# A change to a kernel

A Trainium2 kernel in raw Bass. Each change is traced through the code before it is run; then its result is given, and at the end why.

## The inputs

From the reference program:

~~~python
D_MODEL = 1024
BATCH = 1
SEQ = 256
DEPTH = 2
N_MIXERS = 3
D_PLE = 256
NORM_EPS = 1e-6
Q_BLOCK = 128
NEG_INF = -1e30
MLA_HEADS = 16
MLA_Q_RANK = 384
MLA_KV_RANK = 256
MLA_NOPE = 64
MLA_ROPE = 32
MLA_V = 64
ROPE_THETA = 10000.0
DIL_PATTERNS = ((128, 1), (512, 4), (2048, 16))
DIL_GROUPS = len(DIL_PATTERNS)
DIL_HEADS = 16
DIL_HEAD_DIM = 64
REL_BUCKETS = 32
REL_MAX_DIST = 2048
FOX_HEADS = 16
FOX_HEAD_DIM = 64
D_FF = -(-8 * D_MODEL // (3 * 256)) * 256
GRID_W = 64
CTX_LEN = 256
EPS = 1e-6
NEG_INF_2 = -1e30
DA_HEADS = 4
DA_HEAD_DIM = 64
DA_QK_WIDTH = DA_HEADS * 2 * DA_HEAD_DIM
DA_V_WIDTH = DA_HEADS * 2 * DA_HEAD_DIM
ROPE_AXIS = DA_HEAD_DIM // 2
ROPE_HALF = ROPE_AXIS // 2
SG_CHUNK = 128
SG_GROUPS = 4
SG_WIDTH = 512
SG_GROUP_DIM = SG_WIDTH // SG_GROUPS
NA_HEADS = 8
NA_HEAD_DIM = 64
NA_WIDTH = NA_HEADS * NA_HEAD_DIM
NA_ROWS_MAX = 8
NA_COLS = 16
N_BRANCH = 3
BRANCH_WIDTH = 512
OFF_KA = 0
OFF_VA = OFF_KA + DA_QK_WIDTH
OFF_KC = OFF_VA + DA_V_WIDTH
def setup_inputs(seed=0):
    out = dict(first_inputs(seed))
    for name, value in second_inputs(seed + 1).items():
        if name != "x":
            out[name + "_2"] = value
    return out
def setup_inputs(seed=0):
    import zlib
    import numpy as np
    out = dict(_drawn_inputs(seed))
    spreads = {}
    factors = {'b_ada_2': 4.078,
     'g_norm_mix_2': 8.0,
     'g_norm_ffn_2': 8.0,
     'da_lambda_2': 8.0,
     'da_subln_g_2': 8.0,
     'sg_ln_g_2': 8.0,
     'sg_ln_b_2': 8.0,
     'sg_b_2': 8.0,
     'na_rpb_2': 8.0,
     'moe_b_group_2': 8.0,
     'moe_b_router_2': 8.0,
     'g_final_2': 2.823}
    for name, (base, spread) in spreads.items():
        noise = np.random.default_rng([zlib.crc32(name.encode()), seed]).standard_normal(out[name].shape)
        drawn = base * np.exp(spread * noise) if base else spread * noise
        out[name] = jnp.asarray(drawn.astype(out[name].dtype))
    for name, factor in factors.items():
        out[name] = (out[name] * factor).astype(out[name].dtype)
    return out
~~~

## The kernel

This version passes the check below. Parts that the changes do not touch are left out, as marked.

~~~python
import math
from contextlib import ExitStack
import numpy as np
import concourse.bass as bass
from concourse import mybir
F32 = mybir.dt.float32
F32R = mybir.dt.float32r
I32 = mybir.dt.int32
U32 = mybir.dt.uint32
ALU = mybir.AluOpType
ACT = mybir.ActivationFunctionType
X = mybir.AxisListType.X
P = 128
D = 1024
# ... lines 15 to 17 left out
CT = 256 // P
# ... lines 19 to 22 left out
MLA_H, MLA_QR, MLA_KVR, NOPE, ROT, MLA_V = 16, 384, 256, 64, 32, 64
# ... lines 24 to 36 left out
CAP = 64
MAX_TILES = LT + CT
# ... lines 39 to 41 left out
E_RING = 12
E_EXTRA = 2
EG = 4
N_EG = NE // EG
# ... lines 46 to 49 left out
C_IDENT, C_FLIP, C_CAUSAL, C_NAMASK, C_UPPER = 0, 128, 256, 512, 576
# ... lines 51 to 68 left out
    ar = (t // GRID_W).astype(np.float32)[:, None] * inv
# ... lines 70 to 96 left out
    def next(self, sem, by=1):
# ... lines 98 to 102 left out
    def __init__(self, w, k_tiles, chunks, tiles, split=False):
        self.w, self.k_tiles, self.chunks, self.tiles, self.split = w, k_tiles, chunks, tiles, split
# ... lines 105 to 108 left out
def build_program(nc, I, out):
    ctx = ExitStack()
    with ctx:
        def sb(name, cols, dt=F32, rows=P):
            return ctx.enter_context(nc.sbuf_tensor(name, [rows, cols], dt))
        def sb_twin(name, cols):
            base = -(-nc.sbuf_base // 32) * 32
            t = sb(name, cols)
            return t, nc.alloc_sbuf_tensor_at(name + "_r", [P, cols], F32R, offset=base)
        def sem(name):
            return ctx.enter_context(nc.semaphore(name))
        ring, ring_r = sb_twin("weight_ring", RING * KG * BANK)
        spare, highs = sb_twin("weights_high", 2 * KG * BANK)
        H = sb("hidden", MAX_TILES * D)
        XT, XT_r = sb_twin("x_transposed", KD * MAX_TILES * P)
        Y, Y_r = sb_twin("tokens_out", MAX_TILES * D)
        A, A_r = sb_twin("arena", 18432)
        GT, GT_r = sb_twin("gates", 4 * D)
        C = sb("constants", C_END)
        V = sb("vectors", V_END)
        hs = sb("scaled_rows", 2 * D)
        brow = sb("broadcast_row", D)
        small = sb("small", 256)
# ... lines 132 to 141 left out
        ps = [pair[i // 2][:, i % 2 * BANK:(i % 2 + 1) * BANK] for i in range(8)]
# ... lines 143 to 153 left out
        ident = C[:, C_IDENT:C_IDENT + P]
# ... lines 155 to 164 left out
        def xT(kt, t, tiles=MAX_TILES):
# ... lines 166 to 171 left out
        def ar(a, n):
            return A[:, a:a + n]
# ... lines 174 to 191 left out
        w_in = [sem(f"weights_arrived_{i}") for i in range(E_RING + E_EXTRA)]
# ... lines 193 to 197 left out
        tr_ready, tr_used = sem("transpose_ready"), sem("transpose_used")
# ... lines 199 to 205 left out
        dve_step, act_step, pool_step = sem("vector_step"), sem("scalar_step"), sem("pool_step")
# ... lines 207 to 214 left out
        dil_out, dil_out_used = sem("dil_out_ready"), sem("dil_out_used")
        na_bias_in = [sem(f"na_bias_in_{i}") for i in range(4)]
        na_bias_ready = sem("na_bias_masked")
        na_scores, na_max, na_exp = sem("na_scores_ready"), sem("na_max_ready"), sem("na_exp_ready")
# ... lines 219 to 224 stand in the diff
        gu_ready, esig_ready, hd_ready = sem("expert_gate_up"), sem("expert_sigmoid"), sem("expert_hidden")
        hT_ready, hTs_ready = sem("expert_hiddenT"), sem("expert_hiddenT_copied")
        d_ready, y_ready = sem("expert_down"), sem("expert_y_copied")
        route_ready = sem("route_ready")
        zero_out = sem("zero_out")
        zeros_made, x_in = sem("zeros_made"), [sem(f"x_in_{t}") for t in range(LT)]
# ... lines 231 to 238 stand in the diff
        scratch_out = sem("scratch_out")
        gates_in, ada_bias_in = sem("gates_in"), sem("ada_bias_in")
        low_saved, low_back = sem("x_low_saved"), sem("x_low_back")
# ... lines 242 to 257 left out
        all_tiles = [LT + CT, LT]
        g_kv = [Gemm(I["w_in_2"][i], KD, columns(0, OFF_QA), MAX_TILES, split=True) for i in range(DEPTH)]
        g_qz = [Gemm(I["w_in_2"][i], KD, [columns(OFF_QA, OFF_GATE)[n] for n in (3, 2, 0, 1)], all_tiles[i], split=True)
                for i in range(DEPTH)]
        g_gate = [[Gemm(I["w_in_2"][i], KD, columns(OFF_GATE + b * D + n * BANK, OFF_GATE + b * D + (n + 1) * BANK),
                        all_tiles[i], split=True) for n in range(2) for b in range(3)] for i in range(DEPTH)]
# ... lines 264 to 384 left out
        KAT, QAT, KCT, QCT, VA, VC, U, VV, YC = (2048 * n for n in range(9))
        YA = VV
        YT = KAT
# ... lines 388 to 391 left out
        E_XG, E_MARK, XTOK, RT = 0, 4096, 6144, 10240
        E_SUM, E_SG, E_HD, E_Y, E_HT, IOTA = RT, RT + 1024, RT + 1536, RT + 2048, RT + 3072, RT + 3584
        ROWS, OVER_ROWS = 8, 72
# ... lines 395 to 426 left out
        def mla_units():
# ... lines 428 to 431 left out
            for h in range(MLA_H):
                for t in range(LT):
# ... lines 434 to 436 left out
                    values = [kv[:, k, h, NOPE:NOPE + MLA_V] for k in range(t + 1)]
# ... lines 438 to 471 left out
        vc = ar(VC, 2048).rearrange("p (t h e) -> p t h e", t=4, h=8)
        def diff_units(layer):
            units = []
            for h in range(4):
                for t in range(all_tiles[layer]):
                    k0 = 0 if t < LT else LT * P
                    n = MAX_TILES * P - k0
                    maps = [[(m * BANK, n, qaT[64 * m:64 * m + 64, h, t * P:(t + 1) * P],
                              kaT[64 * m:64 * m + 64, h, k0:], None, None)] for m in range(2)]
                    values = [va[:, k, h, :] for k in range(k0 // P, MAX_TILES)]
                    units.append(Unit(maps, n, 1.0, values, P,
                                      ar(YA + t * 512, 512)[:, h * P:(h + 1) * P], kind="diff", head=h, tile=t))
            return place(units, False)
        def na_steps(layer):
            return [(j, t) for j in range(NA_H // 2) for t in range(all_tiles[layer])]
# ... lines 487 to 495 left out
            return Y[:, a:a + BANK]
        def na_pT(n, m):
            a = 2048 + n % 2 * 2 * BANK + m * BANK
# ... lines 499 to 504 stand in the diff
            return pair[2] if wide(units) else ps[4 + u % 2]
        def held(units):
            return 4 if all(len(unit.maps) == 1 and unit.n_keys <= BANK for unit in units) else 2
# ... lines 508 to 517 left out
        def counted(engine, value):
            if not isinstance(value, int):
                value = engine.snap(value)
                engine.wait_ge(const_in, 48)
            return value
        block = ctx.enter_context(nc.Block())
        @block.sync
        def _(sp):
# ... lines 526 to 528 left out
            def take_slot(c):
# ... lines 530 to 536 left out
                elif slots[c] in (12, 13):
                    sp.wait_ge(route_x, 2 * sum(all_tiles[:layer_now[0] + 1]))
                elif slots[c] >= 10:
                    sp.wait_ge(logits_ready, sum(all_tiles[:layer_now[0] + 1]))
            def stream(g, n):
                col, width = g.chunks[n]
                for i, (k0, kn) in enumerate(g.groups):
# ... lines 544 to 547 left out
                    sp.dma_start(dst, src).then_inc(w_in[slots[c]], 16)
# ... lines 549 to 579 left out
            def load_gate_up(layer, e, c):
                for w, name in enumerate(("moe_w_gate_2", "moe_w_up_2")):
                    for half in range(2):
                        take_slot(c)
                        src = I[name][layer].rearrange("e (p g k) n -> e g p k n", p=P, k=KG)
                        sp.dma_start(slot(c, KG, BANK), src[e, half]).then_inc(w_in[slots[c]], 16)
                        c += 1
                return c
            def load_down(layer, e, c):
                for half in range(2):
                    take_slot(c)
                    src = I["moe_w_down_2"][layer].rearrange("e (p g k) n -> e g p k n", p=P, k=2)
                    sp.dma_start(slot(c, 2, D), src[e, half]).then_inc(w_in[slots[c]], 16)
                    c += 1
                return c
            def experts(layer):
# ... lines 596 to 623 left out
                with sp.If(some > 0):
                    sp.wait_ge(d_ready, (layer + 1) * NE)
                    with sp.Fori(0, n_over) as j:
                        e = sp.value_load(route_i[0:1, bass.ds(j + 1, 1)], min_val=0, max_val=NE - 1)
                        for n, name in enumerate(("moe_w_gate_2", "moe_w_up_2")):
                            src = I[name][layer].rearrange("e (p g k) n -> e g p k n", p=P, k=KG)
                            for half in range(2):
                                sp.dma_start(ring_slot(2 * n + half),
                                             src[bass.ds(e, 1), half][0]).then_inc(over["w_in"], 16)
                        src = I["moe_w_down_2"][layer].rearrange("e (p g k) n -> e g p k n", p=P, k=2)
                        for half in range(2):
                            sp.dma_start(over_down(half),
                                         src[bass.ds(e, 1), half][0]).then_inc(over["w_in"], 16)
                        sp.wait_ge(over["down"], counted(sp, j + 1))
# ... lines 638 to 660 left out
        def _(pe):
            seen, made = Tally(), Tally()
            chunk = [0]
            def next_chunk():
                c = chunk[0]
                pe.wait_ge(w_in[slots[c]], 16 * turns[c])
                chunk[0] += 1
                return c
            def acc_bank():
                n = made.next(acc_ready)
                if n in in_upper:
                    pe.wait_ge(tr_used, made.now(tr_ready))
# ... lines 673 to 677 left out
            def tr_bank():
                n = made.next(tr_ready) - 1
                if n >= 4:
                    pe.wait_ge(tr_used, n - 3)
                return ps[4 + n % 4]
            def copied():
                pe.wait_ge(tr_used, made.now(tr_ready))
# ... lines 685 to 703 left out
            def first_chunk(g, lhs, turned, inside=None):
# ... lines 705 to 709 left out
                for t in dict.fromkeys(t for t, _ in turned):
                    for i, (k0, kn) in enumerate(g.groups):
                        pe.wait_ge(high_ready, split + i + 1)
                        pe.wait_ge(tr_used, turned[t, k0 // 4])
# ... lines 714 to 810 left out
            def turn_rows(tiles, k_tiles=KD, src=rows, order=None, between=None):
                turned = {}
# ... lines 813 to 840 left out
            def attention(units):
                base = {s.name: made.now(s) for s in (s_ready, pT_ready, o_ready)}
                n_held = held(units)
                pe.wait_ge(acc_used, made.now(acc_ready))
                pe.wait_ge(tr_used, made.now(tr_ready))
                def scores(u):
                    unit = units[u]
                    if u >= n_held:
                        pe.wait_ge(exp_ready, base[s_ready.name] + u - n_held + 1)
# ... lines 850 to 857 left out
                def values(u):
                    unit = units[u]
                    pe.wait_ge(pTs_ready, base[pT_ready.name] + u + 1)
                    if u >= 2:
                        pe.wait_ge(o_used, base[o_ready.name] + u - 1)
                    src = unit.pT
                    for k, v in enumerate(unit.values):
                        last = nc.tensor.matmul(ps[6 + u % 2][:, 0:unit.width], src[:, k * P:(k + 1) * P], v,
                                                start=k == 0, stop=k == len(unit.values) - 1)
                    last.then_inc(o_ready, 1)
                    made.next(o_ready)
                def turn_probs(u):
                    unit = units[u]
                    pe.wait_ge(exp_ready, base[s_ready.name] + u + 1)
# ... lines 872 to 874 left out
                    if u >= places:
                        pe.wait_ge(pTs_ready, base[pT_ready.name] + u - places + 1)
# ... lines 877 to 884 left out
                for u in range(len(units)):
# ... lines 886 to 891 left out
                    if u >= 1 and not first:
                        values(u - 1)
                values(len(units) - 1)
                pe.wait_ge(o_used, made.now(o_ready))
            def neighbourhood(layer):
                steps, base = na_steps(layer), na_before(layer)
                def scores(n):
                    j, t = steps[n]
                    k0, nk = na_keys(t)
                    if n >= 2:
                        done = na_max if steps[n - 2][1] < LT else na_exp
                        pe.wait_ge(done, 2 * (base + n - 2) + 2)
                    for m in range(2):
                        last = nc.tensor.matmul(ps[n % 2 * 2 + m][:, 0:nk * P],
                                                qcT[64 * m:64 * m + 64, j, t * P:(t + 1) * P],
                                                kcT[64 * m:64 * m + 64, j, k0 * P:(k0 + nk) * P], start=True, stop=True)
                    last.then_inc(na_scores, 1)
                def turn(n, m):
                    pe.wait_ge(na_exp, 2 * (base + n) + m + 1)
                    if base + n > 0:
                        pe.wait_ge(na_copied[m], base + n)
                    for k in range(na_keys(steps[n][1])[1]):
                        last = nc.tensor.transpose(ps[4 + m][:, k * P:(k + 1) * P], na_probs(n, m)[:, k * P:(k + 1) * P],
                                                   ident)
                    last.then_inc(na_turned[m], 1)
                def values(n):
                    j, t = steps[n]
# ... lines 919 to 930 stand in the diff
                for n in range(len(steps)):
                    turn(n, 0)
# ... lines 933 to 939 stand in the diff
                pe.wait_ge(tr_used, made.now(tr_ready))
                def scores(j, t, groups=(0, 1, 2)):
                    if j > 0:
                        pe.wait_ge(dil_max, 4 * (j - 1) + (2 if t else 4))
# ... lines 944 to 951 left out
                def turn_left(j, i):
# ... lines 953 to 955 left out
                    for k in range(4 if i < 2 else 3):
                        last = nc.tensor.transpose(ps[6][:, k * P:(k + 1) * P],
                                                   dil_probs(j, i)[:, k * P:(k + 1) * P], ident)
# ... lines 959 to 968 left out
                def values(j, i):
                    t, m = PAIR_UNITS[i]
                    pe.wait_ge(dil_copied["left"], 4 * j + i + 1)
                    if i == 0:
                        pe.wait_ge(dil_copied["right"], 2 * j + 2)
                    blocks = [(g, k) for g in range(DIL_G) for k in range(t + 1)]
                    for n, (g, k) in enumerate(blocks):
                        last = nc.tensor.matmul(dil_out_place(i), dil_pT(i)[:, n * P:(n + 1) * P],
                                                dvv[:, k, g, 2 * j + m, :], start=n == 0, stop=n == len(blocks) - 1)
                    last.then_inc(dil_out, 1)
# ... lines 979 to 1001 left out
            def experts(layer):
                tiles = all_tiles[layer]
                pe.wait_ge(acc_used, made.now(acc_ready))
                pe.wait_ge(tr_used, made.now(tr_ready))
# ... lines 1006 to 1015 left out
                def dispatch(g, j):
# ... lines 1017 to 1019 left out
                    for kt in (2 * j, 2 * j + 1):
                        for t in range(tiles):
                            if kt == 0:
                                pe.wait_ge(spread_ready, N_EG * sum(all_tiles[:layer]) + g * tiles + t + 1)
# ... lines 1024 to 1026 left out
                def halves(bank, kt):
                    return bank[kt % 2 * CAP:(kt % 2 + 1) * CAP, :]
                def gate_up(e, m):
                    if m == 0:
                        pe.wait_ge(xg_ready, b + (e // EG + 1) * EG)
                        if e >= 1:
                            pe.wait_ge(summed, b + e)
# ... lines 1034 to 1043 left out
                def down(e):
# ... lines 1045 to 1074 left out
                with pe.If(some > 0):
                    with pe.Fori(0, n_over) as j:
                        pe.wait_ge(over["marked"], counted(pe, j + 1))
# ... lines 1078 to 1081 left out
                        last.then_inc(over["xT"], 1)
                        pe.wait_ge(over["xT_copied"], j + 1)
                        pe.wait_ge(over["w_in"], 96 * j + 96)
# ... lines 1085 to 1089 left out
                        last.then_inc(over["gate_up"], 1)
                        pe.wait_ge(over["hidden"], counted(pe, j + 1))
                        turn(ps[5], 0).then_inc(over["hiddenT"], 1)
                        pe.wait_ge(over["hiddenT_copied"], j + 1)
# ... lines 1094 to 1101 left out
                        last.then_inc(over["down"], 1)
                        pe.wait_ge(over["y_copied"], j + 1)
# ... lines 1104 to 1115 left out
            def turn_kv(n, done):
                if n == 0:
# ... lines 1118 to 1120 left out
                    nc.tensor.transpose(bank[:, 0:DEPTH * 6 * KD], gate_rows[0:DEPTH * 6 * KD, 0:P],
                                        ident[0:DEPTH * 6 * KD, 0:DEPTH * 6 * KD]).then_inc(tr_ready, 1)
# ... lines 1123 to 1132 left out
            def close_block(i, g_o):
                opening, mid, ff = ada[("mla_o", "dil_o")[i]], ada[f"mid{i}"], ada[f"ff{i}"]
                turned = turn_rows(LT, src=y_tile)
# ... lines 1136 to 1138 left out
                turned = turn_rows(LT)
# ... lines 1140 to 1150 left out
                turned = turn_rows(LT, src=h_tile)
# ... lines 1152 to 1157 left out
            turned = turn_rows(LT)
# ... lines 1159 to 1161 left out
            for i in range(DEPTH):
# ... lines 1163 to 1168 left out
                turned = turn_rows(MAX_TILES, order=entry_order[i], between=ada["entry"][1] if i == 0 else None)
                entry_turned.append(turned)
                product(g_kv[i], x_early, turn_chunk(g_kv[i], lambda n: n in (0, 2)), turned)
# ... lines 1172 to 1184 left out
                branch_turned = []
                def turn_branch():
                    for t in range(tiles):
                        transposes([ar(BRANCH[len(branch_turned)] + t * 512 + j * P, P) for j in range(4)])
                    branch_turned.append(made.now(tr_ready))
                def first_branch():
                    pe.wait_ge(src_ready, seen.next(src_ready))
                    turn_branch()
                gate_ahead(g_gate[i][0], x_late, i, first_branch)
                for n in range(6):
# ... lines 1195 to 1203 stand in the diff
                product(g_out[i], x_late, turned=turned)
                turned = {}
                route_turned.append(turned)
                def turn_back(t):
                    pe.wait_ge(route_x, seen.next(route_x, 2))
                    for g in range(2):
                        transposes([xT(4 * g + j, t) for j in range(4)])
# ... lines 1211 to 1213 left out
                    for kt in range(KD):
                        last = nc.tensor.matmul(ps[t][0:36, 0:P], router_w[:, kt * 36:(kt + 1) * 36], xT(kt, t),
                                                start=kt == 0, stop=kt == KD - 1)
                    last.then_inc(logits_ready, 1)
                for t in range(tiles):
                    pe.wait_ge(src_ready, seen.next(src_ready))
                    for k in range(0, KD, 4):
                        transposes([rows(t)[:, j * P:(j + 1) * P] for j in range(k, k + 4)])
                        turned[t, k // 4] = made.now(tr_ready)
# ... lines 1223 to 1244 left out
        def _(act):
            seen, made = Tally(), Tally()
            steps = [0]
            u_base = [0]
            def link(ins):
                steps[0] += 1
                ins.then_inc(act_step, 1)
                act.wait_ge(act_step, steps[0])
# ... lines 1253 to 1260 left out
            def high_parts(g, n, only=None):
                for i, (k0, kn) in enumerate(g.groups):
# ... lines 1263 to 1265 left out
                    act.wait_ge(w_in[slots[c]], 16 * turns[c])
                    if high_free[s]:
                        act.wait_ge(*high_free[s])
                    nc.scalar.activation(high(s, kn, width), slot(c, kn, width), ACT.Copy).then_inc(high_ready, 1)
# ... lines 1270 to 1272 left out
            def ada_copy(p):
                act.wait_ge(acc_ready, ada_number[p])
                act.wait_ge(acc_used, ada_number[p] - 1)
                nc.scalar.activation(ada_row(p), acc_place(ada_number[p]), ACT.Copy).then_inc(acc_used, 1)
            def attention(units):
                base = u_base[0]
                def copy_probs(u):
                    unit = units[u]
                    act.wait_ge(pT_ready, base + u + 1)
                    if u >= 2:
                        act.wait_ge(o_ready, base + u - 1)
                    n = len(unit.values) * P
                    nc.scalar.activation(unit.pT[:, 0:n], turned_probs(units, u)[:, 0:n],
                                         ACT.Copy).then_inc(pTs_ready, 1)
                for u, unit in enumerate(units):
                    act.wait_ge(max_ready, base + u + 1)
                    if u >= held(units):
                        act.wait_ge(pT_ready, base + u - held(units) + 1)
# ... lines 1291 to 1296 left out
                    last.then_inc(exp_ready, 1)
                    if u >= 1:
                        copy_probs(u - 1)
                copy_probs(len(units) - 1)
# ... lines 1301 to 1306 stand in the diff
                        act.wait_ge(na_max, 2 * (base + n) + m + 1)
                        if n >= 2:
                            act.wait_ge(na_turned[m], base + n - 1)
                        probs, c = na_probs(n, m)[:, 0:width], na_stat(n) + m
                        src = probs if t < LT else ps[n % 2 * 2 + m][:, 0:width]
                        nc.scalar.activation(probs, src, ACT.Exp, bias=small[:, 64 + c:65 + c], scale=-1.0,
                                             accum_out=small[:, 80 + c:81 + c]).then_inc(na_exp, 1)
                    act.wait_ge(na_turned[0], base + n + 1)
# ... lines 1315 to 1320 stand in the diff
                    probs, c = dil_probs(j, i), dil_stat(j, i)
                    nc.scalar.activation(probs, probs, ACT.Exp, bias=small[:, 64 + c:65 + c], scale=-1.0,
                                         accum_out=small[:, 80 + c:81 + c]).then_inc(dil_exp, 1)
                def left(j, i):
# ... lines 1325 to 1328 left out
                    nc.scalar.activation(dil_pT(i)[:, 0:n], ps[6][:, 0:n], ACT.Copy).then_inc(dil_copied["left"], 1)
# ... lines 1330 to 1421 left out
            def weigh(t):
                act.wait_ge(gather_in[t], seen.next(gather_in[t], 32))
                y = ar(YG + 2 * t * D, D)
                nc.scalar.activation(y, y, ACT.Copy, scale=route[:, t:t + 1]).then_inc(weighed, 1)
# ... lines 1426 to 1463 left out
            def expert_rows(layer, g, j):
# ... lines 1465 to 1469 left out
                nc.scalar.activation(A[:, a:a + BANK], pair_bank(n), ACT.Copy).then_inc(xg_ready, 1)
            def expert_halves(layer, e):
# ... lines 1472 to 1477 left out
                nc.scalar.activation(A[own(e), E_SUM:E_SUM + 2 * BANK], pair[0][other(e), :],
                                     ACT.Copy).then_inc(halves_ready, 1)
            def expert_sigmoid(layer, e):
                act.wait_ge(summed, layer * NE + e + 1)
                nc.scalar.activation(A[own(e), E_SG:E_SG + BANK], A[own(e), E_SUM:E_SUM + BANK],
                                     ACT.Sigmoid).then_inc(esig_ready, 1)
            def expert_y(layer, e):
# ... lines 1485 to 1488 left out
                nc.scalar.activation(A[own(e), E_Y:E_Y + D], pair[1][other(e), :], ACT.Copy).then_inc(y_half, 1)
# ... lines 1490 to 1496 left out
            for layer in range(DEPTH):
# ... lines 1498 to 1554 left out
                with act.If(some > 0):
                    for n in range(2):
                        act.wait_ge(ys_out[n], 16 * (layer + 1) * NE // 2)
                    with act.Fori(0, n_over) as j:
                        act.wait_ge(over["gate_up"], j + 1)
                        nc.scalar.activation(A[own(0), E_SUM:E_SUM + 2 * BANK], pair[0][other(0), :],
                                             ACT.Copy).then_inc(over["halves"], 1)
                        act.wait_ge(over["summed"], j + 1)
                        nc.scalar.activation(A[own(0), E_SG:E_SG + BANK], A[own(0), E_SUM:E_SUM + BANK],
                                             ACT.Sigmoid).then_inc(over["sigmoid"], 1)
                        act.wait_ge(over["down"], j + 1)
                        nc.scalar.activation(A[own(0), E_Y:E_Y + D], pair[1][other(0), :],
                                             ACT.Copy).then_inc(over["y_half"], 1)
                        act.wait_ge(over["y_out"], counted(act, 16 * j + 16))
# ... lines 1569 to 1575 left out
        def _(pool):
# ... lines 1577 to 1651 left out
            for layer in range(DEPTH):
# ... lines 1653 to 1692 left out
                base = na_before(layer)
                for k in range(4, len(biased)):
                    pool.wait_ge(na_max, 2 * (base + biased[k - 4]) + 2)
# ... lines 1696 to 1698 left out
                pool.wait_ge(na_out, base + len(na_steps(layer)))
                nc.gpsimd.dma_start(A_r[:, XL:XL + KD * MAX_TILES * P], low_dram).then_inc(low_back, 16)
# ... lines 1701 to 1728 left out
                with pool.If(some > 0):
                    with pool.Fori(0, n_over) as j:
                        pool.wait_ge(over["y_copied"], counted(pool, j + 1))
                        nc.gpsimd.dma_start(ys_dram[bass.ds(j * CAP + NE * CAP, CAP), :],
                                            A[0:CAP, E_Y:E_Y + D]).then_inc(over["y_out"], 16)
                        pool.wait_ge(over["y_out"], counted(pool, 16 * j + 16))
# ... lines 1735 to 1742 left out
        def _(dve):
            seen, made = Tally(), Tally()
            tt, ts, stt = nc.vector.tensor_tensor, nc.vector.tensor_scalar, nc.vector.scalar_tensor_tensor
            copy, red = nc.vector.tensor_copy, nc.vector.tensor_reduce
            def v(ins, signal=dve_step):
                ins.then_inc(signal, 1)
                dve.wait_ge(signal, made.next(signal))
            def started(ins):
                ins.then_inc(dve_step, 1)
# ... lines 1752 to 1772 left out
            def spread(col, n, width):
                return col.unsqueeze(2).broadcast_to([P, n, width])
# ... lines 1775 to 1834 left out
            def first_low_parts(g):
                for i, (k0, kn) in enumerate(g.groups):
                    c, s, width = g.first[0] + i, g.first_split[0] + i, g.chunks[0][1]
                    dve.wait_ge(high_ready, s + 1)
                    tt(slot(c, kn, width, ring_r), slot(c, kn, width), high(s, kn, width), ALU.subtract).then_inc(low_ready, 1)
# ... lines 1840 to 1897 left out
            def neighbourhood(layer):
                steps, base = na_steps(layer), na_before(layer)
                masked = [layer * 8]
                def row_min(n):
                    j, t = steps[n]
                    c = 64 + na_stat(n)
                    dve.wait_ge(na_scores, base + n + 1)
# ... lines 1905 to 1912 left out
                    for m in range(2):
                        if n >= 2:
                            dve.wait_ge(na_turned[m], base + n - 1)
                        v(nc.vector.tensor_tensor_reduce(
                            out=na_probs(n, m), in0=ps[n % 2 * 2 + m], in1=na_bias(k, m), scale=1.0, scalar=3.0e38,
                            op0=ALU.add, op1=ALU.min, accum_out=small[:, c + m:c + m + 1]), na_max)
                def copy_second(n):
                    width = na_keys(steps[n][1])[1] * P
                    dve.wait_ge(na_turned[1], base + n + 1)
# ... lines 1922 to 1943 stand in the diff
                    t, m = PAIR_UNITS[i]
                    if m == 0:
                        dve.wait_ge(dil_scores, 2 * j + (1 if t else 2))
                    if i == 0:
# ... lines 1948 to 1959 left out
                def right(j, i):
# ... lines 1961 to 1963 left out
                    v(copy(dil_pT(i)[:, BANK:], ps[7][:, 0:2 * P]), dil_copied["right"])
                def left(j, i):
# ... lines 1966 to 1968 left out
                    copy(dil_pT(i), ps[6][:, 0:3 * P]).then_inc(dil_copied["left"], 1)
# ... lines 1970 to 2064 left out
            def ada_spread(host, n):
                for p in ada_hosts.get((host, n), []):
                    layer, m = pieces[p]
                    part = m // 2
# ... lines 2069 to 2075 left out
            def close_block(i, g_o):
# ... lines 2077 to 2120 left out
                for n in range(2):
                    for t in range(LT):
                        bank = product_bank()
                        v(tt(rows(0)[:, 0:BANK], bank[:, :], ar(PSIG + (n * LT + t) * BANK, BANK), ALU.mult), acc_used)
                        part = h_tile(t)[:, n * BANK:(n + 1) * BANK]
# ... lines 2126 to 2249 left out
            def dil_copy(n):
                g, part, half = n // 6, n % 6 // 2, n % 2
# ... lines 2252 to 2255 left out
            for n in range(19):
                if n < 18:
                    g, part, half = n // 6, n % 6 // 2, n % 2
# ... lines 2259 to 2271 left out
            def rope_axial(dst, bank, t, scratch):
                x = bank.rearrange("p (m a b e) -> p m a b e", m=8, a=2, b=2)
                turned = scratch[:, 512:1024]
# ... lines 2275 to 2291 left out
            def mark(layer, g):
# ... lines 2293 to 2296 left out
                for t in range(tiles):
                    slots_ = marks_of(g, t)
                    at = [route[:, ROWS + (k * MAX_TILES + t) * N_EG + g:ROWS + (k * MAX_TILES + t) * N_EG + g + 1]
# ... lines 2300 to 2302 left out
            def experts(layer):
                b = layer * NE
                def sums(e):
                    dve.wait_ge(halves_ready, b + e + 1)
                    part = A[own(e), E_SUM:E_SUM + 2 * BANK]
                    tt(part, pair[0][own(e), :], part, ALU.add).then_inc(summed, 1)
                def hidden(e):
                    hd, gate_ = A[own(e), E_HD:E_HD + BANK], A[own(e), E_SUM:E_SUM + BANK]
                    dve.wait_ge(summed, b + e + 1)
# ... lines 2312 to 2314 left out
                    tt(hd, gate_, A[own(e), E_SG:E_SG + BANK], ALU.mult).then_inc(gated, 1)
                    dve.wait_ge(gated, b + e + 1)
                    tt(hd, A[own(e), E_SUM + BANK:E_SUM + 2 * BANK], hd, ALU.mult).then_inc(hd_ready, 1)
                def y_sum(e):
                    dve.wait_ge(y_half, b + e + 1)
                    part = A[own(e), E_Y:E_Y + D]
                    tt(part, pair[1][own(e), :], part, ALU.add).then_inc(y_ready, 1)
                def hidden_turned(e):
# ... lines 2323 to 2325 left out
                    copy(A[:, E_HT + e % 2 * 256:E_HT + e % 2 * 256 + 256], ps[5][:, 0:256]).then_inc(hTs_ready, 1)
                say(misc_ask)
                for e in range(NE):
# ... lines 2329 to 2333 left out
                    hidden(e)
# ... lines 2335 to 2338 left out
                hidden_turned(NE - 1)
                y_sum(NE - 1)
                over, n_over = ov[layer], all_tiles[layer] * P * 2 // CAP
                some = dve.value_load(route_i[0:1, 0:1], min_val=0, max_val=n_over)
# ... lines 2343 to 2360 stand in the diff
                        part = A[own(0), E_SUM:E_SUM + 2 * BANK]
                        tt(part, pair[0][own(0), :], part, ALU.add).then_inc(over["summed"], 1)
                        dve.wait_ge(over["summed"], j + 1)
# ... lines 2364 to 2371 stand in the diff
                        dve.wait_ge(over["y_half"], j + 1)
                        part = A[own(0), E_Y:E_Y + D]
                        tt(part, pair[1][own(0), :], part, ALU.add).then_inc(over["y_copied"], 1)
            for layer in range(DEPTH):
                tiles = all_tiles[layer]
# ... lines 2377 to 2489 left out
                v(ts(brow[:, 0:P], brow[:, 0:P], 1.0 - lam_init, None, ALU.mult))
                for t in range(tiles):
                    for h in range(4):
                        y = ar(YA + t * 512 + h * P, P)
                        v(stt(y, y, small[:, 48 + t * 4 + h:49 + t * 4 + h], brow[:, 0:P], ALU.mult, ALU.mult))
                say(port_free)
                say(src_ready)
                def branch_parts(k):
                    for t in range(tiles):
                        dst = A_r[:, YT:YT + 6144].rearrange("p (k t c) -> p k t c", k=12, t=MAX_TILES)
# ... lines 2500 to 2505 stand in the diff
                    for t in range(tiles):
# ... lines 2507 to 2514 stand in the diff
                    for t in range(tiles):
                        bank = product_bank()
                        answered()
                        y = y_tile(t)[:, half * BANK:(half + 1) * BANK]
# ... lines 2519 to 2521 left out
                        else:
                            v(tt(rows(0)[:, 0:BANK], bank[:, :], sg, ALU.mult), acc_used)
                            v(tt(y, y, rows(0)[:, 0:BANK], ALU.add), src_ready if n == 5 else dve_step)
                for t in range(tiles):
                    for g in range(2):
                        bank = turned_bank()[:, :].rearrange("p (k c) -> p k c", k=4)
                        parts(*x4_parts(A_r[:, XL:XL + 4096], ar(XL, 4096))(g, t, 4)[:2], bank)
# ... lines 2529 to 2534 left out
                for n in range(2):
                    for t in range(tiles):
                        bank = product_bank()
                        v(tt(rows(0)[:, 0:BANK], bank[:, :], gate(0, t, n), ALU.mult), acc_used)
                        part = h_tile(t)[:, n * BANK:(n + 1) * BANK]
# ... lines 2540 to 2612 left out
                for k in range(2):
                    pick(k, 0, ranks)
                    place, expert_, _ = picked(k)
# ... lines 2616 to 2719 left out
~~~

## The check

Each version is built for the chip and then run in the instruction-level simulator with its race detector on. The run must end, and the outputs must be finite and agree with the reference within bounds. A version can fail by a data race, a semaphore race, a deadlock, NaN or inf, wrong values, a read of memory that it has not written, or a refusal by the build. The simulator fills memory that was never written with NaN and refuses most reads of bytes that still belong to an earlier tile.

## Change 1, to the kernel above

~~~diff
--- before.py
+++ after.py
@@ -219,6 +219,8 @@
         na_turned = [sem("na_turned_0"), sem("na_turned_1")]
         na_copied = [sem("na_copied_0"), sem("na_copied_1")]
         na_out, na_out_used = sem("na_out_ready"), sem("na_out_used")
+        na_inverse, na_inverse_turned, na_inverse_copied = (sem("na_inverse_" + n) for n in ("ready", "turned", "copied"))
+        na_split = sem("na_rows_split")
         spread_ready = sem("expert_slots_marked")
         ys_out = [sem("expert_y_out_0"), sem("expert_y_out_1")]
         xt_ready, xg_ready = sem("expert_xT_ready"), sem("expert_xT_copied")
@@ -231,8 +233,8 @@
         gather_in = [sem(f"gather_in_{t}") for t in range(MAX_TILES)]
         weighed, x_turned = sem("first_expert_weighed"), sem("x_scaled_and_shifted")
         gated, halves_ready, summed, y_half = (sem("expert_" + n) for n in ("gated", "halves", "summed", "y_half"))
-        ov = [{n: sem(f"over{i}_{n}") for n in ("marked", "marked_one", "moved", "w_in", "xT", "xT_copied", "gate_up", "halves", "summed", "sigmoid", "gated", "y_half", "hidden",
-                                               "hiddenT", "hiddenT_copied", "down", "y_copied", "y_out")}
+        ov = [{n: sem(f"over{i}_{n}") for n in ("marked", "vector_step", "w_in", "xT", "xT_copied", "gate_up", "halves", "summed",
+                                               "sigmoid", "y_half", "hidden", "hiddenT", "hiddenT_copied", "down", "y_copied", "y_out")}
               for i in range(DEPTH)]
         final_ready = sem("final_ready")
         result_out = sem("result_out")
@@ -499,6 +501,10 @@
             return Y[:, a:a + BANK]
         def na_stat(n):
             return n % 4 * 2
+        def na_spread(n):
+            return brow[:, 256 + n % 2 * P:256 + (n % 2 + 1) * P]
+        def na_scale(n):
+            return brow[:, 512 + n % 2 * P:512 + (n % 2 + 1) * P]
         def wide(units):
             return max(len(unit.values) for unit in units) > BANK // P
         def turned_probs(units, u):
@@ -919,12 +925,14 @@
                     k0, nk = na_keys(t)
                     if n >= 2:
                         pe.wait_ge(na_out_used, base + n - 1)
+                    pe.wait_ge(na_inverse, base + n + 1)
+                    nc.tensor.transpose(ps[6 + n % 2][:, P:2 * P], na_spread(n), ident).then_inc(na_inverse_turned, 1)
                     for m in range(2):
                         pe.wait_ge(na_copied[m], base + n + 1)
-                        for k in range(nk):
-                            last = nc.tensor.matmul(ps[6 + n % 2][:, m * 64:m * 64 + 64],
-                                                    na_pT(n, m)[:, k * P:(k + 1) * P], vc[:, k0 + k, 2 * j + m, :],
-                                                    start=k == 0, stop=k == nk - 1)
+                    for k in range(nk):
+                        for m in range(2):
+                            last = nc.tensor.matmul(ps[6 + n % 2][64 * m:64 * m + 64, 0:P], vc[:, k0 + k, 2 * j + m, :],
+                                                    na_pT(n, m)[:, k * P:(k + 1) * P], start=k == 0, stop=k == nk - 1)
                     last.then_inc(na_out, 1)
                 scores(0)
                 scores(1)
@@ -933,7 +941,9 @@
                     if n + 2 < len(steps):
                         scores(n + 2)
                     turn(n, 1)
-                    values(n)
+                    if n >= 1:
+                        values(n - 1)
+                values(len(steps) - 1)
                 pe.wait_ge(na_out_used, base + len(steps))
             def dilated():
                 pe.wait_ge(acc_used, made.now(acc_ready))
@@ -1195,9 +1205,12 @@
                     b = n % 3
                     if n > 0:
                         product(g_gate[i][n], x_late)
-                    if n < 2:
+                    if n < 1:
                         turn_branch()
-                    pe.wait_ge(tr_used, branch_turned[b])
+                    if b < 2:
+                        pe.wait_ge(tr_used, branch_turned[b])
+                    else:
+                        pe.wait_ge(na_split, i + 1)
                     product(g_branch[i][n], lambda kt, t, b=b: [
                         A_r[:, a:a + P] for a in (YT + ((b * 4 + kt) * MAX_TILES + t) * P, BRANCH[b] + (t * 4 + kt) * P)])
                 turned = turn_rows(tiles, src=y_tile)
@@ -1301,6 +1314,9 @@
                 u_base[0] += len(units)
             def neighbourhood(layer):
                 steps, base = na_steps(layer), na_before(layer)
+                def copy_inverse(n):
+                    act.wait_ge(na_inverse_turned, base + n + 1)
+                    nc.scalar.activation(na_scale(n), ps[6 + n % 2][:, P:2 * P], ACT.Copy).then_inc(na_inverse_copied, 1)
                 for n, (j, t) in enumerate(steps):
                     width = na_keys(t)[1] * P
                     for m in range(2):
@@ -1315,6 +1331,9 @@
                     if n >= 2:
                         act.wait_ge(na_out, base + n - 1)
                     nc.scalar.activation(na_pT(n, 0)[:, 0:width], ps[4][:, 0:width], ACT.Copy).then_inc(na_copied[0], 1)
+                    if n >= 1:
+                        copy_inverse(n - 1)
+                copy_inverse(len(steps) - 1)
             def dilated():
                 def exps(j, i):
                     act.wait_ge(dil_max, 4 * j + i + 1)
@@ -1922,22 +1941,24 @@
                     if n >= 2:
                         dve.wait_ge(na_out, base + n - 1)
                     v(copy(na_pT(n, 1)[:, 0:width], ps[5][:, 0:width]), na_copied[1])
+                def inverse(n):
+                    dve.wait_ge(na_exp, 2 * (base + n + 1))
+                    c = 80 + na_stat(n)
+                    v(nc.vector.reciprocal(small[:, c:c + 2], small[:, c:c + 2]))
+                    v(copy(na_spread(n).rearrange("p (m e) -> p m e", m=2), spread(small[:, c:c + 2], 2, 64)), na_inverse)
                 def finish(n):
                     j, t = steps[n]
-                    c = 80 + na_stat(n)
-                    v(nc.vector.reciprocal(small[:, c:c + 2], small[:, c:c + 2]))
                     dve.wait_ge(na_out, base + n + 1)
-                    dst = ar(YC + t * 512 + j * 128, 128).rearrange("p (m e) -> p m e", m=2)
-                    v(tt(dst, ps[6 + n % 2][:, 0:128].rearrange("p (m e) -> p m e", m=2), spread(small[:, c:c + 2], 2, 64),
-                         ALU.mult), na_out_used)
+                    dve.wait_ge(na_inverse_copied, base + n + 1)
+                    v(tt(ar(YC + t * 512 + j * P, P), ps[6 + n % 2][:, 0:P], na_scale(n), ALU.mult), na_out_used)
                 row_min(0)
                 for n in range(len(steps)):
                     if n + 1 < len(steps):
                         row_min(n + 1)
                     copy_second(n)
+                    inverse(n)
                     if n >= 1:
                         finish(n - 1)
-                dve.wait_ge(na_exp, 2 * (base + len(steps)))
                 finish(len(steps) - 1)
             def dilated():
                 def biased(j, i):
@@ -2343,18 +2364,19 @@
                 with dve.If(some > 0):
                     dve.wait_ge(y_ready, b + NE)
                     dve.wait_ge(xt_ready, b + NE)
+                    steps_ = all_tiles[layer] + 2
                     with dve.Fori(0, n_over) as j:
                         for t in range(all_tiles[layer]):
                             slots_ = marks_of(0, t)[:, 0:CAP]
                             at = [route[:, OVER_ROWS + k * MAX_TILES + t:OVER_ROWS + k * MAX_TILES + t + 1] for k in range(2)]
-                            ts(slots_, ar(IOTA, CAP), at[0], None, ALU.is_equal).then_inc(over["marked_one"], 1)
-                            dve.wait_ge(over["marked_one"], counted(dve, all_tiles[layer] * j + t + 1))
+                            ts(slots_, ar(IOTA, CAP), at[0], None, ALU.is_equal).then_inc(over["vector_step"], 1)
+                            dve.wait_ge(over["vector_step"], counted(dve, steps_ * j + t + 1))
                             last = stt(slots_, ar(IOTA, CAP), at[1], slots_, ALU.is_equal, ALU.add)
                         last.then_inc(over["marked"], 1)
                         dve.wait_ge(over["marked"], j + 1)
                         part = route[:, OVER_ROWS:OVER_ROWS + 2 * MAX_TILES]
-                        ts(part, part, -float(CAP), None, ALU.add).then_inc(over["moved"], 1)
-                        dve.wait_ge(over["moved"], j + 1)
+                        ts(part, part, -float(CAP), None, ALU.add).then_inc(over["vector_step"], 1)
+                        dve.wait_ge(over["vector_step"], counted(dve, steps_ * j + steps_ - 1))
                         dve.wait_ge(over["xT"], j + 1)
                         copy(A[:, E_XG:E_XG + 512], ps[4][:, :]).then_inc(over["xT_copied"], 1)
                         dve.wait_ge(over["halves"], j + 1)
@@ -2364,8 +2386,8 @@
                         dve.wait_ge(over["sigmoid"], j + 1)
                         hd = A[own(0), E_HD:E_HD + 512]
                         tt(hd, A[own(0), E_SUM:E_SUM + 512], A[own(0), E_SG:E_SG + 512],
-                           ALU.mult).then_inc(over["gated"], 1)
-                        dve.wait_ge(over["gated"], j + 1)
+                           ALU.mult).then_inc(over["vector_step"], 1)
+                        dve.wait_ge(over["vector_step"], counted(dve, steps_ * j + steps_))
                         tt(hd, A[own(0), E_SUM + 512:E_SUM + 1024], hd, ALU.mult).then_inc(over["hidden"], 1)
                         dve.wait_ge(over["hiddenT"], j + 1)
                         copy(A[:, E_HT:E_HT + 256], ps[5][:, 0:256]).then_inc(over["hiddenT_copied"], 1)
@@ -2500,6 +2522,12 @@
                         low = A_r[:, BRANCH[k] + t * 512:BRANCH[k] + (t + 1) * 512]
                         parts(dst[:, k * 4:k * 4 + 4, t, :], low.rearrange("p (k c) -> p k c", k=4),
                               turned_bank()[:, :].rearrange("p (k c) -> p k c", k=4))
+                def rows_split():
+                    for t in range(tiles):
+                        dst = A_r[:, YT:YT + 6144].rearrange("p (k t c) -> p k t c", k=12, t=MAX_TILES)[:, 8:12, t, :]
+                        src, low = (a[:, YC + t * 512:YC + (t + 1) * 512].rearrange("p (k c) -> p k c", k=4) for a in (A, A_r))
+                        v(copy(dst, src))
+                        v(tt(low, src, dst, ALU.subtract), na_split if t == tiles - 1 else dve_step)
                 branch_parts(0)
                 for n in range(6):
                     half, b = n // 3, n % 3
@@ -2507,8 +2535,10 @@
                         bank = product_bank()
                         v(copy(ar(MERGED_SIG + t * 512, BANK), bank[:, :]), acc_used)
                         say(act_req)
-                    if n < 2:
-                        branch_parts(n + 1)
+                    if n == 0:
+                        branch_parts(1)
+                    if n == 1:
+                        rows_split()
                     if n == 0:
                         say(misc_ask)
                         say(misc_ask)
~~~

### Trace

1. Hunks in order.
 - New semaphores `na_inverse`, `na_inverse_turned`, `na_inverse_copied`, `na_split`.
 - `ov` loses `marked_one`, `moved`, `gated` and gains `vector_step`.
 - `na_spread(n)` is brow columns 256:512 in two slots. `na_scale(n)` is brow 512:768 in two slots.
 - PE `values(n)`: a transpose into `ps[6 + n % 2][:, P:2 * P]`, then matmuls whose outputs are partitions 64m:64m+64, columns 0:P.
 - PE loop: values run one step late.
 - PE branch loop: only one `turn_branch` call is left in it, at n=0; branch 2 waits `na_split`.
 - ACT: `copy_inverse` reads ps[6/7] columns 128:256 into brow, one step late.
 - DVE: `inverse(n)` added, `finish(n)` rewritten.
 - DVE overflow loop: three waits move onto `vector_step`.
 - DVE: `rows_split` replaces `branch_parts(2)`.

2. Is there room for the semaphores? Four are added at the top. Each `ov` had 18 names and now has 16, so two layers return four. The net is zero.

3. Do the `vector_step` values add up? With LT = 2 and CT = 2, layer 0 has 4 tiles and `steps_` = 6. Trip j=0: mask increments give 1 to 4 with waits `steps_ * j + t + 1` = 1..4; the shift gives 5, waited as `steps_ - 1` = 5; the product gives 6, waited as 6. Trip j=1 runs 7..12 with the same waits. Layer 1 has `steps_` = 4: 1, 2, 3, 4, and the last trip, j, ends at 4j+4. One engine increments and waits each value before the next increment, so no other increment can meet a wait.

4. Does the transposed product compute the right thing? The stationary operand `vc[:, k0 + k, 2 * j + m, :]` is [128 keys, 64]; the moving operand pT is [128 keys, 128 queries]. The output is [64, 128] at partition 0 or 64, a legal column position. `na_spread` holds inverse m at columns 64m..64m+63 by query row; its transpose has partition 64m+e and column q equal to the inverse of head m at q. The multiplication in `finish` is elementwise on matching axes. It has one PSUM input, and its second input, `na_scale`, is in SBUF.

5. Do the interleaved groups damage each other? Order for nk = 2: k0m0 start, k0m1 start, k1m0, k1m1. Both groups share a bank, but m=0 writes quadrants 0-1 and m=1 quadrants 2-3. The Trainium skill's PSUM page says a start clears bits over the bank only in the written quadrants, and clears no data. The transposed columns 128:256 keep their data, and nothing accumulates there later. The sums are sound.

6. Slot reuse. `inverse(n)` overwrites `na_spread(n-2)`. On DVE, `finish(n-2)` ran in trip n-1 after `dve.wait_ge(na_out, base + n - 1)`, and that matmul completed behind the transpose of n-2. `copy_inverse(n)` overwrites `na_scale(n-2)`: its transpose waits `na_out_used` at base+n-1, signalled by `finish(n-2)`. The same wait covers reuse of bank 6 or 7. `small` rotates over four steps; `row_min(n+4)` is issued after `inverse(n)`, and exp(n+4) waits for its `na_max`. Other writers of brow 256:768, such as a prefetch, are in left-out lines; no verdict rests on them.

7. Could the loops lock?
 - Trip 0: PE runs scores 0 and 1, turn(0,0), scores(2), turn(0,1), no values. ACT exponentiates and copies pT(0,0). DVE runs row_min(0), row_min(1), copy_second(0), inverse(0).
 - Trip 1: PE turn(1,0), scores(3), turn(1,1), values(0), needing `na_inverse` ≥ base+1 and both copies at base+1, all from trip 0. ACT copies pT(1,0), then copy_inverse(0) waits for that transpose. DVE finish(0) waits `na_out` and `na_inverse_copied`, both reachable.
 - Middle trip n: copy_second(n) waits `na_out` base+n-1, that is values(n-2), issued in PE trip n-1. values(n-1) waits finish(n-3), done in DVE trip n-2.
 - Last: values(len-1) and copy_inverse(len-1) follow the loops; DVE inverse(len-1) precedes finish(len-1), so no cycle appears.

8. Who keeps ACT and PE apart in ps[6 + n % 2]? PE issues:
 `nc.tensor.transpose(ps[6 + n % 2][:, P:2 * P], na_spread(n), ident).then_inc(na_inverse_turned, 1)`
 and then only `pe.wait_ge(na_copied[m], base + n + 1)` before the matmuls into columns 0:P of that bank. ACT issues:
 `act.wait_ge(na_inverse_turned, base + n + 1)` and the copy of `ps[6 + n % 2][:, P:2 * P]`, signalling `na_inverse_copied`.
 The only waiter on `na_inverse_copied` is DVE `finish`. Does `na_copied` stand in for it? In trip 1, ACT's pT(0,0) copy was signalled in trip 0 and DVE's copy_second(0) likewise, so both are met before values(0). The transpose completes, semaphore 1 releases ACT, and PE is already feeding 2·nk matmuls into bank 6.
 Bytes are disjoint: the ACT read is bytes 512..1023 of the bank and the PE write 0..511. Partitions overlap in all four quadrants. The Trainium skill's PSUM page says a TensorE write against a ScalarE read in one bank and quadrant collides even at disjoint columns, and asks for a semaphore guard by bank. No such guard is printed here; the pair is unordered at every step.

9. Was this present before? Formerly bank 6 + n%2 held only the values output, read after `na_out` and released by `na_out_used`. The overlap is new with the transpose sharing the bank. Between `finish` (DVE) and ACT's copy the waits do order the accesses; between DVE and PE too. Only the ACT copy against same-step matmuls is open.

10. Branch 2. `rows_split` writes YT + 4096..6143, the old KCT, after all scores finished. Index 8+kt, tile t lies at (8+kt)·512 + t·128, which matches `YT + ((b * 4 + kt) * MAX_TILES + t) * P`. The low part, YC + t·512 + kt·128, has `finish`'s layout; `BRANCH` itself is in left-out lines. The copy rounds into A_r, is waited on, then the subtract is in place with equal patterns. `na_split` fires once per layer on the last tile, so `i + 1` is exact.

11. Turn counts: `first_branch` turns branch 0, n=0 turns branch 1; `branch_turned` has entries 0 and 1 and b=2 never indexes it. DVE takes branch_parts(0) and (1), two sets of banks. They agree.

12. Weighing. Counts, layouts, slot reuse and waits close. The one open place is step 8: ACT reading bank 6 or 7 while PE accumulates into the same bank and quadrants, with nothing ordering them, from the first neighbourhood step. The check counts a PSUM bank conflict as a data race. The remaining doubt is whether the detector judges by bank or only by bytes; by bytes the version would pass. The forecast is a bank conflict.

Verdict before the run: it fails with a data race (chance of passing: 35 in 100).

### Result

The version failed with a data race.

~~~text
PsumBankConflict: PSUM bank conflict (core 0): Activation READ(banks6) and the earlier PE WRITE(banks6) both use PSUM bank 6, partitions 0-31, and nothing orders them: the earlier instruction is PE instruction #5177 and engine Activation is only synchronized with PE instructions through #5170.
Prior Instruction I-7873 :  PE Matmult out=[dt.float32@banks6_set:[[1024, 64], [1, 128]]] in=[dt.float32@tokens_out_set+2432:[[4096, 128], [1, 128]], dt.float32@arena_set+11776:[[18432, 128], [1, 64]]] start_tensor_calc=False stop_tensor_calc=True tile_size=(128, 64) tile_position=(0, 0) 
Current Instruction I-15856 : ACT Activation wait:S[na_inverse_turned]>=1 out=[dt.float32@broadcast_row_set+512:[[1024, 128], [1, 128]]] in=[dt.float32@banks6_set+128:[[1024, 128], [1, 128]], 0, 1, 0] func=ActivationFunctionType.Copy  update:S[na_inverse_copied]++1
~~~

## Trying a fix

Step 8 found this: PE instruction #5177 is an m = 0 matmul of `values(n)` into bank 6, and the Activation `I-15856` is `copy_inverse`, released by the transpose alone, reading `banks6_set+128`. PE must wait for `na_inverse_copied` between that transpose and its matmuls.

~~~diff
--- before.py
+++ after.py
@@ -928,4 +928,5 @@
                     pe.wait_ge(na_inverse, base + n + 1)
                     nc.tensor.transpose(ps[6 + n % 2][:, P:2 * P], na_spread(n), ident).then_inc(na_inverse_turned, 1)
+                    pe.wait_ge(na_inverse_copied, base + n + 1)
                     for m in range(2):
                         pe.wait_ge(na_copied[m], base + n + 1)
~~~

The wait puts every matmul of step n behind ACT's read of its bank. No cycle appears: `copy_inverse(n)` needs that transpose and, before it, `turn(n + 1, 0)` and `values(n - 1)`, all issued earlier on PE. Counts rise once per step, and the next increment needs the next transpose, behind this wait. The remaining risk is a fault hidden behind the first, such as another writer of `brow` in left-out lines. Chance of passing: 85 in 100.

The patched version passed the check.

The run confirms that one wait on PE, after the transpose and before the matmuls, closes the conflict, and the check finds no second fault behind it; the patched version was not run on a chip. It cures the fault and keeps the whole change, giving up the overlap of ACT's copy with the same step's matmuls. "PE must wait" is too strong: transposing after the matmuls would order them too.

## Why change 1 failed

The rule is from the Trainium skill's PSUM page: two engines may not use one bank and quadrant at once, even in different columns. Before the change a bank held one result per step, kept apart by `na_out` and `na_out_used`. A chip would be harmed where the accesses overlap: the page measured that pairing at disjoint columns, with an error status and mostly wrong read data.

The trace in hindsight. Step 8 decided it, finding that nothing orders ACT's copy with the matmuls of the same step. The result also settles step 12's doubt: the checker judges by bank, since the read columns 128:256 and the written columns 0:128 share no byte.

Step 3 takes LT = 2 from a left-out line. Step 6 left the other writers of `brow` open, and step 10 left `BRANCH` open. The failing run does not close them; the patched version keeps both parts unchanged and passes the check.

To carry over. When a change lets two engines use one PSUM bank, as a second result beside an accumulation does, check that waits order every two accesses of different engines to the same bank and quadrant, reads included. Either order will do, and disjoint columns are no protection.
